# One transformer layer with windowed attention, pooled mixing and 32 routed experts

A Trainium2 kernel in raw Bass, and a series of changes to it. Each change is traced through the code, then its result is given.

The kernel runs one layer over 512 prompt rows and 32 decode rows: attention and pooling branches, a gated merge, an output projection, routing, and then 32 experts. The sync engine streams weights into two alternating buffers and loads 64 sorted rows per expert into `x_rows`, while the pool engine scatters rows and results to DRAM. In the expert phase the tensor engine transposes rows, multiplies by the gate and up weights, transposes the hidden values and multiplies by the down weights, with PSUM banks chosen by the parity of the expert. The vector and scalar engines empty those banks, and a further loop handles items for rows beyond an expert's first 64. No order between engines is automatic: every hand-over between engines, and most between vector instructions, rests on a counted semaphore.

## The inputs

The reference program's inputs, by name, type and shape:

~~~text
x_prompt: float32 [1, 512, 1024]
x_sample: float32 [8, 4, 1024]
cache_k: float32 [1, 8, 128, 2, 64]
cache_v: float32 [1, 8, 128, 2, 64]
state_pool: float32 [1, 8, 15, 1024]
norm_mix_g: float32 [1, 1024]
w_in: float32 [1, 1024, 4352]
q_norm_g: float32 [1, 64]
k_norm_g: float32 [1, 64]
attn_sinks: float32 [1, 16]
w_attn_branch: float32 [1, 1024, 1024]
pool_mix_w: float32 [1, 4, 256, 256]
pool_scale: float32 [1, 1024]
w_pool_branch: float32 [1, 1024, 1024]
w_out: float32 [1, 1024, 1024]
norm_ffn_g: float32 [1, 1024]
w_route_group: float32 [1, 1024, 4]
b_route_group: float32 [1, 4]
w_route_expert: float32 [1, 1024, 32]
b_route_expert: float32 [1, 32]
w_expert_gate: float32 [1, 32, 1024, 512]
w_expert_up: float32 [1, 32, 1024, 512]
w_expert_down: float32 [1, 32, 512, 1024]
~~~

## The kernel

This version passes the check below. Parts that the changes do not touch are left out, as marked.

~~~python
from contextlib import ExitStack
import numpy as np
import concourse.bass as bass
from concourse import mybir
ALU = mybir.AluOpType
ACT = mybir.ActivationFunctionType
AX_X = mybir.AxisListType.X
F32 = mybir.dt.float32
BF16 = mybir.dt.bfloat16
U32 = mybir.dt.uint32
I32 = mybir.dt.int32
P = 128
D = 1024
KD = D // P
SEQ = 512
DEC_B, DEC_S = 8, 4
DEC = DEC_B * DEC_S
T = SEQ + DEC
NT = 5
ROWS = [P, P, P, P, DEC]
HALF = T // 2
PAST_LEN = 2048
HD = 64
NKV, NI = 2, 8
NH = NKV * NI
WIN = 128
POOL_W = (2, 4, 8, 16)
PAST_U = 15
KV_OFF, U_OFF, GA_OFF, GP_OFF = 1024, 1280, 2304, 3328
EPS = 1e-6
NG, EG = 4, 8
NE = NG * EG
DE = 512
JX, JH = D // P, DE // P
C = 64
ROWS_SORTED = 2 * T
NOV = (ROWS_SORTED - 1) // C
XW = D + 8
NSLOT = 2
UNROLL = 2
BIG = 4096.0
MASKED = -1.0e30
UP = 16
USEG = UP + DEC_S
UW = UP + SEQ + DEC_B * USEG
CONST = {}
_at = 0
for _name, _n in (("ident", 128), ("dec_mask", 4 * 160), ("cos", NT * 32), ("sin", NT * 32),
                  ("inv_count", 4 * 16), ("live", NT), ("group_rank", NG), ("expert_rank", EG),
                  ("expert_id", NE), ("row", 1), ("chunk_edge", 8), ("item", NOV), ("strict", NE)):
    CONST[_name] = (_at, _n)
    _at += _n
NCONST = _at
def constants():
    c = np.zeros((P, NCONST), np.float32)
    def put(name, value):
        a, n = CONST[name]
        c[:, a:a + n] = np.asarray(value, np.float32).reshape(-1, n)
    put("ident", np.eye(P))
    m = np.full((P, 4, 160), MASKED, np.float32)
    for row in range(P):
        bb, s = row // 64, row % DEC_S
        for g in range(4):
            m[row, g, s + 1:128] = 0
            first = 128 + (2 * g + bb) * DEC_S
            m[row, g, first:first + s + 1] = 0
    put("dec_mask", m.reshape(P, -1))
    pos = np.zeros((P, NT), np.float32)
    for t in range(4):
        pos[:, t] = t * P + np.arange(P)
    pos[:, 4] = PAST_LEN + np.arange(P) % DEC_S
    inv = (np.float32(10000.0) ** (-np.arange(32, dtype=np.float32) * np.float32(2.0 / HD))).astype(np.float32)
    ang = pos[:, :, None] * inv[None, None, :]
    put("cos", np.cos(ang).reshape(P, -1))
    put("sin", np.sin(ang).reshape(P, -1))
    put("inv_count", np.array([[1.0 / min(w, t + 1) for t in range(16)] for w in POOL_W]).reshape(1, -1))
    live = np.ones((P, NT), np.float32)
    live[DEC:, 4] = 0
    put("live", live)
    put("group_rank", NG - np.arange(NG))
    put("expert_rank", EG - np.arange(EG))
    put("expert_id", np.arange(NE))
    put("row", np.arange(P).reshape(P, 1))
    put("chunk_edge", C * (1 + np.arange(8)))
    put("item", np.arange(NOV))
    return c
def constants_bf16():
    import ml_dtypes
    q, k = np.arange(P)[:, None], np.arange(P)[None, :]
    band = np.concatenate([np.where(k > q, 0, MASKED), np.where(k <= q, 0, MASKED)], axis=1)
    return np.concatenate([np.eye(P), q < k, np.ones((P, P)), band, band], axis=1).astype(ml_dtypes.bfloat16)
def above(eng, sem, value):
    if isinstance(value, int) and value <= 0:
        return
    eng.wait_ge(sem, value)
def build(nc, a, o):
    with ExitStack() as ctx:
        def sb(name, shape, dt=F32):
            return ctx.enter_context(nc.sbuf_tensor(name, shape, dt))
        def sem(name):
            return ctx.enter_context(nc.semaphore(name))
        x = sb("x", [P, NT, D])
        const = sb("const", [P, NCONST])
        cbf = sb("cbf", [P, 3 * P + 512], BF16)
        g_mix = sb("g_mix", [P, KD])
        p_scale = sb("p_scale", [P, KD])
        sinks = sb("sinks", [P, NKV, NI])
        neg_sink = sb("neg_sink", [P, NI, NKV])
        dec_sink = sb("dec_sink", [P, 2])
        eps = sb("eps", [P, 1])
        r_bias = sb("r_bias", [P, NG + NE])
        w_route = sb("w_route", [P, KD, NG + NE])
        stat = sb("stat", [P, 3, NT])
        z_stat = sb("z_stat", [P, 2, 3, 8])
        a_stat = sb("a_stat", [P, 2, 4, 8])
        d_stat = sb("d_stat", [P, 4, 4])
        kT_pad = sb("kT_pad", [P, NKV, T])
        ARENA = 43648
        arena = sb("arena", [P, ARENA])
        def split(v, shape):
            if len(shape) == 1:
                return v
            names = "abcd"[:len(shape)]
            return v.rearrange(f"p ({' '.join(names)}) -> p {' '.join(names)}", **dict(zip(names, shape)))
        def area(at, *shape):
            n = int(np.prod(shape))
            assert at + n <= ARENA
            return split(arena[:, at:at + n], shape)
# ... lines 129 to 136 left out
        WORK = 35456
# ... lines 138 to 163 left out
        R = 22528
# ... lines 165 to 168 left out
        EW = 31104
# ... lines 170 to 175 left out
        PAD_AT = 30760
        OV = 38800
# ... lines 178 to 190 left out
        ps = ctx.enter_context(nc.psum_tensor("ps", [P, 8, 512], F32))
        def cc(name, *shape):
            at, n = CONST[name]
            return split(const[:, at:at + n], shape or (n,))
# ... lines 195 to 197 left out
        sorted_rows = nc.dram_tensor("sorted_rows", (ROWS_SORTED + C, XW), F32, kind="Internal").ap()
        y_dram = nc.dram_tensor("y_dram", (2 * T, D), F32, kind="Internal").ap()
# ... lines 200 to 264 left out
        item_ready = sem("item_ready")
        gu_full = [sem(f"gu_full{s}") for s in range(NSLOT)]
        dn_full = [sem(f"dn_full{s}") for s in range(NSLOT)]
        xr_full = [sem(f"xr_full{s}") for s in range(2)]
        xe_ready = sem("xe_ready")
        xe_taken = sem("xe_taken")
        gu_ready = sem("gu_ready")
        silu_ready = sem("silu_ready")
        hid_ready = sem("hid_ready")
        hidT_ready = sem("hidT_ready")
        hidT_taken = sem("hidT_taken")
        dn_ready = sem("dn_ready")
        y_taken = [sem("y_taken_dve"), sem("y_taken_act")]
        row_own = sem("row_own")
        row_i_ready = sem("row_i_ready")
        y_out = [sem(f"y_out{s}") for s in range(2)]
        passed_pe, passed_pool, passed_sp = (sem(f"passed_{e}") for e in ("pe", "pool", "sp"))
        kv_out = sem("kv_out")
        nu_out = sem("nu_out")
        back_in = [sem(f"back_in{t}") for t in range(NT)]
        fin_ready = sem("fin_ready")
        fin_out = sem("fin_out")
        N_CONST = 10
        w_in = a["w_in"]
        STEPS = (NE - 2) // UNROLL
        def slot(n, *shape):
            return area(w_slot[n % 2], *shape)
        def head_groups():
            for n in range(8):
                b, g = n // 2, n % 2
                yield n, b, 4 * g, (P if b == 0 else 2 * P), ([0] if b == 0 else [b - 1, b])
        turns = [(n, kb, v) for n, b, g, w, tiles in head_groups() for kb in range(len(tiles)) for v in range(NKV)]
        first_turn = [next(k for k, tn in enumerate(turns) if tn[0] == n) for n in range(8)] + [len(turns)]
        assert len(turns) % 2 == 0
        def take_probsT(eng, copy, k):
            eng.wait_ge(pT_ready, k + 1)
            n = turns[k][0] if k < len(turns) else 8 + k - len(turns)
            above(eng, o_ready, n)
            w = 512 if k < len(turns) else 256
            copy(probsT[k % 4][:, 0:w], ps[:, 4 + k % 2, 0:w]).then_inc(pT_taken[k % 2], 1)
        def scratch():
            at = [R]
            def take(*shape):
                n = int(np.prod(shape))
                at[0] += n
                assert at[0] <= R + 2048
                return area(at[0] - n, *shape)
            return take
# ... lines 313 to 324 left out
        def _(sp):
            def k_major(v):
                return v.rearrange("(k p) n -> p k n", p=P)
            sp.dma_start(const[:], a["const"]).then_inc(const_in, 16)
            sp.dma_start(x[:, 0, :], a["x"][0:P, :]).then_inc(x_in[0], 16)
            sp.dma_start(g_mix[:], a["g_mix"]).then_inc(const_in, 16)
            for t in range(1, NT):
                sp.dma_start(x[0:ROWS[t], t, :], a["x"][t * P:t * P + ROWS[t], :]).then_inc(x_in[t], 16)
            sp.dma_start(slot(0, KD, 256), k_major(w_in[:, KV_OFF:U_OFF])).then_inc(w_full[0], 16)
            sp.dma_start(cbf[:], a["cbf"]).then_inc(const_in, 16)
            sp.dma_start(p_scale[:], a["p_scale"]).then_inc(const_in, 16)
            sp.dma_start(g_qk[:, 0, :], a["gq"].partition_broadcast(P)).then_inc(const_in, 16)
            sp.dma_start(g_qk[:, 1, :], a["gk"].partition_broadcast(P)).then_inc(const_in, 16)
            sp.dma_start(sinks[:].rearrange("p v i -> p (v i)"), a["sinks"].partition_broadcast(P)).then_inc(const_in, 16)
            sp.dma_start(dec_sink[:, 0:1], a["dec_sinks"]).then_inc(const_in, 16)
            sp.dma_start(r_bias[:, 0:NG], a["b_group"].partition_broadcast(P)).then_inc(const_in, 16)
            sp.dma_start(r_bias[:, NG:], a["b_expert"].partition_broadcast(P)).then_inc(const_in, 16)
            for g in range(2):
                if g == 1:
                    sp.wait_ge(w_used, 1)
                dst = slot(1 + g, KD, NKV, 256)
                for v in range(NKV):
                    at = v * 512 + g * 256
                    sp.dma_start(dst[:, :, v, :], k_major(w_in[:, at:at + 256])).then_inc(w_full[(1 + g) % 2], 16)
            sp.dma_start(w_route[:, :, 0:NG], k_major(a["w_group"])).then_inc(route_in, 16)
            sp.dma_start(w_route[:, :, NG:], k_major(a["w_expert"])).then_inc(route_in, 16)
# ... lines 351 to 353 left out
            for n in range(3, 5):
                sp.wait_ge(w_used, n - 1)
                at = U_OFF + 512 * (n - 3)
                sp.dma_start(slot(n, KD, 512), k_major(w_in[:, at:at + 512])).then_inc(w_full[n % 2], 16)
            sp.wait_ge(w_used, 4)
            sp.dma_start(slot(5, KD, 256), k_major(a["w_mix"])).then_inc(w_full[1], 16)
            def load_merge(m, s):
                cols = bass.ts(m, P)
                dst = area(w_slot[s], 4, KD, P)
                for j, off in ((0, GA_OFF), (1, GP_OFF)):
                    sp.dma_start(dst[:, j], k_major(w_in[:, off:off + D])[:, :, cols]).then_inc(w_full[s], 16)
                att = a["w_attn"].rearrange("(v i d) n -> v d i n", v=NKV, i=NI)
                for v in range(NKV):
                    sp.dma_start(dst[64 * v:64 * v + 64, 2], att[v][:, :, cols]).then_inc(w_full[s], 16)
                sp.dma_start(dst[:, 3], k_major(a["w_pool"])[:, :, cols]).then_inc(w_full[s], 16)
            sp.wait_ge(w_used, 5)
            load_merge(0, 0)
            sp.wait_ge(w_used, 6)
            load_merge(1, 1)
            sp.wait_ge(o_taken, 12)
            sp.wait_ge(kv_out, 16 * 6)
            sp.wait_ge(nu_out, 16 * 3)
            for kk in range(2):
                sp.dma_start(w_out[:, 4 * kk:4 * kk + 4, :], k_major(a["w_out"])[:, 4 * kk:4 * kk + 4, :])\
                  .then_inc(wo_in, 16)
            with sp.Fori(0, KD // 2 - 1) as it:
                for s in range(2):
                    m = it * 2 + s
                    sp.wait_ge(branch_ready, m * 2 + 2)
                    load_merge(m + 2, s)
            def load_gu(e, s):
                sp.dma_start(w_up[s], a["w_eu"][bass.ds(e, 1)].squeeze(0)).then_inc(gu_full[s], 16)
                sp.dma_start(w_gate[s], a["w_eg"][bass.ds(e, 1)].squeeze(0)).then_inc(gu_full[s], 16)
            def load_down(e, s):
                sp.dma_start(w_down[s], a["w_ed"][bass.ds(e, 1)].squeeze(0)).then_inc(dn_full[s], 16)
            def load_x(first, s):
                sp.dma_start(x_rows[s][0:C, :], sorted_rows[bass.ds(first, C), :]).then_inc(xr_full[s], 16)
            sp.wait_ge(branch_ready, 2 * KD)
            sp.dma_start(g_ffn, a["g_ffn"].partition_broadcast(P)).then_inc(gffn_in, 16)
            for s in range(NSLOT):
                load_gu(s, s)
                if s < NSLOT - 1:
                    load_down(s, s)
            sp.wait_ge(place_ready, 1)
            load_down(NSLOT - 1, NSLOT - 1)
            sp.wait_ge(sorted_out, 16 * 2 * NT)
            sp.wait_ge(pad_out, 32)
            for e in range(3):
                if e > 1:
                    sp.wait_ge(xe_taken, 1)
                load_x(sp.value_load(start_i[0:1, e:e + 1], min_val=0, max_val=ROWS_SORTED), e % 2)
            def follow(e, k, rows_left=True):
                sp.wait_ge(gu_ready, e + 1)
                if rows_left:
                    sp.wait_ge(xe_taken, e + 2)
                    sp.sem_inc(passed_sp, 1)
                    first = sp.value_load(start_i[0:1, bass.ds(e + 3, 1)], min_val=0, max_val=ROWS_SORTED)
                    load_x(first, (k + 1) % 2)
                load_gu(e + NSLOT, k % NSLOT)
                sp.wait_ge(dn_ready, e + 1)
                load_down(e + NSLOT, k % NSLOT)
            with sp.Fori(0, (NE - NSLOT) // UNROLL - 1) as it:
                for k in range(UNROLL):
                    follow(it * UNROLL + k, k)
            for k in range(UNROLL):
                follow(NE - NSLOT - UNROLL + k, k, rows_left=NE - NSLOT - UNROLL + k + 3 < NE)
            sp.wait_ge(item_ready, 1)
            sp.wait_ge(dn_ready, NE)
            n_item = sp.value_load(n_item_i[0:1, 0:1], min_val=0, max_val=NOV)
            with sp.If(n_item > 0):
                with sp.Fori(0, n_item) as i:
                    expert = sp.value_load(item_i[0:1, 0, bass.ds(i, 1)], min_val=0, max_val=NE - 1)
                    first = sp.value_load(item_i[0:1, 1, bass.ds(i, 1)], min_val=0, max_val=ROWS_SORTED)
                    load_x(first, 0)
                    load_gu(expert, 0)
                    load_down(expert, 0)
                    sp.wait_ge(y_out[0], i * 16 + 16 * (NE // 2 + 1))
                    sp.sem_inc(passed_sp, 1)
            for s in range(2):
                sp.wait_ge(y_out[s], 16 * (NE // 2))
            for t in range(NT):
                r = ROWS[t]
                for c in range(2):
                    sp.dma_start(y_back[t][c][0:r, :], y_dram[c * T + t * P:c * T + t * P + r, :])\
# ... lines 438 to 443 left out
        def _(pool):
# ... lines 445 to 469 left out
            pool.wait_ge(pool_own, 1)
            quarters = sorted_rows[ROWS_SORTED:, :].rearrange("c (q n) -> (c q) n", q=4)
            for h in range(2):
                pool.dma_start(quarters[h * P:(h + 1) * P, :], pad).then_inc(pad_out, 16)
            pool.wait_ge(place_ready, 1)
            for t in range(NT):
                r = ROWS[t]
                for c in range(2):
                    pool.indirect_dma_start(
                        out=sorted_rows, out_offset=bass.IndirectOffsetOnAxis(ap=place_i[0:r, t, c:c + 1], axis=0),
                        in_=hn[0:r, t, :], in_offset=None).then_inc(sorted_out, 16)
            def put_y(e, s):
                pool.wait_ge(y_taken[0], e + 1)
                pool.wait_ge(y_taken[1], e + 1)
                pool.wait_ge(row_i_ready, e + 1)
                pool.sem_inc(passed_pool, 1)
                pool.indirect_dma_start(
                    out=y_dram, out_offset=bass.IndirectOffsetOnAxis(ap=row_i[s][0:C, :], axis=0),
                    in_=y_rows[s][0:C, :], in_offset=None, bounds_check=2 * T - 1, oob_is_err=False)\
                    .then_inc(y_out[s], 16)
            with pool.Fori(0, NE // 2) as it:
                for s in range(2):
                    put_y(it * 2 + s, s)
            pool.wait_ge(item_ready, 1)
            n_item = pool.value_load(n_item_i[0:1, 0:1], min_val=0, max_val=NOV)
            with pool.If(n_item > 0):
                with pool.Fori(0, n_item) as i:
                    put_y(i + NE, 0)
        @block.scalar
        def _(act):
            def copy(out, in_):
                return act.activation(out, in_, ACT.Copy)
# ... lines 502 to 531 left out
            def exponentials(n, w):
                act.wait_ge(nmax_ready, n + 1)
                s = n % 2
                pb = split(probs[s][:, 0:8 * w], (4, NKV, w))
                for i in range(4):
                    for v in range(NKV):
                        c = i * NKV + v
                        act.activation(pb[:, i, v, :], ps[:, i, v * w:(v + 1) * w], ACT.Exp,
                                       bias=a_stat[:, s, 0, c:c + 1], accum_out=a_stat[:, s, 1, c:c + 1])
                act.activation(a_stat[:, s, 3, :], a_stat[:, s, 2, :], ACT.Exp).then_inc(exp_ready, 1)
# ... lines 542 to 565 left out
            for m in range(KD):
# ... lines 567 to 570 left out
                ins.then_inc(mix_taken, 1)
            def sigmoids(q, h, first=False):
                act.wait_ge(gates_ready, q + 1)
                if not first:
                    act.wait_ge(merged_ready, q - 1)
                for j in range(2):
                    ins = act.activation(gates[h][j], ps[:, 4 * h + j, 0:HALF], ACT.Sigmoid)
                ins.then_inc(sig_ready, 1)
# ... lines 579 to 583 left out
            def take_hnT(t):
                act.wait_ge(hnT_ready, t + 1)
                above(act, logit_ready, t - 1)
                r = ROWS[t]
                copy(hnT[t % 2][:, 4:8, 0:r], split(ps[:, 5, :], (4, P))[:, :, 0:r]).then_inc(hnT_taken[1], 1)
# ... lines 589 to 603 left out
            def take_hidT(e, s):
                act.wait_ge(hidT_ready, e + 1)
                copy(hidT[s], split(ps[:, 4 + s, 0:JH * C], (JH, C))).then_inc(hidT_taken, 1)
            def do_silu(e, s):
                act.wait_ge(gu_ready, e + 1)
                act.activation(silu[s][0:C, :], ps[64:64 + C, 2 + s, :], ACT.Silu).then_inc(silu_ready, 1)
            def take_y(e, s, before):
                act.wait_ge(dn_ready, e + 1)
                above(act, y_out[s], before * 16)
                copy(y_rows[s][0:C, 512:1024], ps[64:64 + C, 6 + s, :]).then_inc(y_taken[1], 1)
            def step(e, k, half):
                s = k % 2
                take_hidT(e - 1, 1 - s)
                do_silu(e, s)
                take_y(e - 1, 1 - s, half - (1 - s))
# ... lines 619 to 635 left out
        def _(dve):
            own = [0]
            def link(ins):
                own[0] += 1
                ins.then_inc(dve_own, 1)
                dve.wait_ge(dve_own, own[0])
            def over(v, n):
                return v.unsqueeze(2).to_broadcast((v.shape[0], v.shape[1], n))
            def across(v, n):
                return v.unsqueeze(1).to_broadcast((v.shape[0], n, v.shape[1]))
            tt, ts, stt = dve.tensor_tensor, dve.tensor_scalar, dve.scalar_tensor_tensor
            dve.wait_ge(const_in, 16 * N_CONST)
            dve.wait_ge(zeros_set, 3 + KD + 4)
            for c in range(2):
                g = g_qk[:, c, :]
                for half in range(2):
                    own_half, other = slice(32 * half, 32 * half + 32), slice(32 - 32 * half, 64 - 32 * half)
                    tt(rot[:, 2 * c, :, own_half], cc("cos", NT, 32), across(g[:, own_half], NT), ALU.mult)
                    link(tt(rot[:, 2 * c + 1, :, own_half], cc("sin", NT, 32), across(g[:, other], NT), ALU.mult))
                link(ts(rot[:, 2 * c + 1, :, 0:32], rot[:, 2 * c + 1, :, 0:32], -1.0, None, ALU.mult))
            link(ts(neg_sink[:].rearrange("p i v -> p v i"), sinks[:], -1.0, None, ALU.mult))
            link(ts(dec_sink[:, 1:2], dec_sink[:, 0:1], -1.0, None, ALU.mult))
            for t in range(NT + 1):
                if t < NT:
                    r = ROWS[t]
                    dve.wait_ge(root_ready, t + 1)
                    above(dve, xsT_ready, t - 1)
                    link(dve.reciprocal(stat[0:r, 2, t:t + 1], stat[0:r, 1, t:t + 1]))
                    ts(xs[t % 2][0:r, :], x[0:r, t, :], stat[0:r, 2, t:t + 1], None, ALU.mult).then_inc(xs_ready, 1)
                if t > 0:
                    r, at = ROWS[t - 1], (t - 1) * P
# ... lines 667 to 743 left out
            def maxima(n, i0, w):
                s = n % 2
                dve.wait_ge(s_ready, n + 1)
                link(dve.tensor_reduce(split(a_stat[:, s, 0, :], (4, NKV)), ps[:, 0:4, 0:2 * w].rearrange("p i (v k) -> p i v k", v=NKV),
                                       AX_X, ALU.max, negate=True))
                ns = neg_sink[:, i0:i0 + 4, :].rearrange("p i v -> p (i v)")
                link(tt(a_stat[:, s, 0, :], a_stat[:, s, 0, :], ns, ALU.min))
                tt(a_stat[:, s, 2, :], a_stat[:, s, 0, :], ns, ALU.subtract).then_inc(nmax_ready, 1)
            def normalise(n, w):
                s = n % 2
                dve.wait_ge(exp_ready, n + 1)
                link(tt(a_stat[:, s, 1, :], a_stat[:, s, 1, :], a_stat[:, s, 3, :], ALU.add))
                link(dve.reciprocal(a_stat[:, s, 1, :], a_stat[:, s, 1, :]))
                for c in range(8):
                    v = probs[s][:, c * w:(c + 1) * w]
                    ins = ts(v, v, a_stat[:, s, 1, c:c + 1], None, ALU.mult)
                ins.then_inc(p_ready, 1)
# ... lines 761 to 774 left out
            link(ts(d_stat[:, 0, :], d_stat[:, 0, :], dec_sink[:, 1:2], None, ALU.min))
            ts(d_stat[:, 2, :], d_stat[:, 0, :], dec_sink[:, 0:1], None, ALU.add).then_inc(nmax_ready, 1)
            dve.wait_ge(exp_ready, 9)
            link(tt(d_stat[:, 1, :], d_stat[:, 1, :], d_stat[:, 3, :], ALU.add))
# ... lines 779 to 785 left out
            def merge(m, q, h):
                dve.wait_ge(sig_ready, q + 1)
                dve.wait_ge(branch_ready, q + 1)
                for j in range(2):
                    tt(gated[h][j], gates[h][j], ps[:, 4 * h + 2 + j, 0:HALF], ALU.mult).then_inc(gated_own, 1)
                dve.wait_ge(gated_own, q * 2 + 2)
                out = mergedT[:, bass.ds(m, 1), h * HALF:(h + 1) * HALF].squeeze(1)
                tt(out, gated[h][0], gated[h][1], ALU.add).then_inc(merged_ready, 1)
# ... lines 794 to 796 left out
            def take_hnT(t):
                dve.wait_ge(hnT_ready, t + 1)
                above(dve, logit_ready, t - 1)
                r = ROWS[t]
                dve.tensor_copy(hnT[t % 2][:, 0:4, 0:r], split(ps[:, 4, :], (4, P))[:, :, 0:r])\
                   .then_inc(hnT_taken[0], 1)
# ... lines 803 to 821 left out
            def first_hot(hot, values, best, rank, tmp, n):
                link(tt(tmp, values, over(best, n), ALU.is_equal))
                link(tt(tmp, tmp, across(rank, NT), ALU.mult))
                link(dve.tensor_reduce(w_second, tmp, AX_X, ALU.max))
                link(tt(hot, tmp, over(w_second, n), ALU.is_equal))
# ... lines 827 to 834 left out
            link(dve.tensor_reduce(e_max1, picked, AX_X, ALU.max))
            first_hot(e_hot1, picked, e_max1, cc("expert_rank"), e_tmp, EG)
            link(stt(picked, e_hot1, -3.0e38, picked, ALU.mult, ALU.add))
            link(dve.tensor_reduce(e_max2, picked, AX_X, ALU.max))
            tt(e_diff, e_max2, e_max1, ALU.subtract).then_inc(diff_ready, 1)
            first_hot(e_hot2, picked, e_max2, cc("expert_rank"), e_tmp, EG)
            for g in range(NG):
                cols = slice(g * EG, (g + 1) * EG)
                tt(hot1[:, :, cols], e_hot1, g_hot[:, :, g:g + 1].to_broadcast((P, NT, EG)), ALU.mult)
                ins = tt(hot2[:, :, cols], e_hot2, g_hot[:, :, g:g + 1].to_broadcast((P, NT, EG)), ALU.mult)
            link(ins)
            link(tt(wide, hot1, hot2, ALU.add))
            tt(one_hot_bf[:], wide, over(cc("live"), NE), ALU.mult).then_inc(choice_ready, 1)
            dve.wait_ge(choice_ready, 1)
            for c, hot in ((0, hot1), (1, hot2)):
                link(tt(wide, hot, across(cc("expert_id"), NT), ALU.mult))
                link(dve.tensor_reduce(hn[:, :, D + 1 + 2 * c:D + 2 + 2 * c], wide, AX_X, ALU.add))
            dve.wait_ge(gexp_ready, 2)
            link(dve.tensor_reduce(g_share, g_exp, AX_X, ALU.add))
            link(dve.reciprocal(g_share, g_share))
            link(ts(w_second, e_exp, 1.0, None, ALU.add))
            link(dve.reciprocal(w_second, w_second))
            link(tt(w_first, g_share, w_second, ALU.mult))
# ... lines 858 to 863 left out
            def exclusive_sum(out, v, cum):
                link(dve.memset(cum[0][:, 0:NE], 0.0))
                link(dve.memset(cum[1][:, 0:NE], 0.0))
                link(dve.tensor_copy(cum[0][:, NE:], v))
                n, s = 1, 0
                while n < NE:
                    link(tt(cum[1 - s][:, NE:], cum[s][:, NE:], cum[s][:, NE - n:2 * NE - n], ALU.add))
                    n, s = 2 * n, 1 - s
                link(tt(out, cum[s][:, NE:], v, ALU.subtract))
# ... lines 873 to 881 left out
            dve.tensor_copy(place_i[:, :, 0:1], vec[0].unsqueeze(2))
            dve.tensor_copy(place_i[:, :, 1:2], vec[1].unsqueeze(2)).then_inc(place_ready, 1)
            def row_chain(n):
                dve.wait_ge(row_own, n)
            def take_x(e, s, full):
                dve.wait_ge(xr_full[s], full)
                dve.tensor_copy(row_meta[s][0:C, :], x_rows[s][0:C, D:D + 5]).then_inc(row_own, 1)
                dve.wait_ge(xe_ready, e + 1)
                dve.tensor_copy(xT[s], split(ps[:, s, :], (JX, C))).then_inc(xe_taken, 1)
            N_ROW = 8
            def weights(e, s, expert):
                m, t = row_meta[s][0:C, :], row_tmp[0:C, :]
                row_chain(e * N_ROW + 1)
                ts(t[:, 0:1], m[:, 1:2], expert, m[:, 2:3], ALU.is_equal, ALU.mult).then_inc(row_own, 1)
                ts(t[:, 1:2], m[:, 3:4], expert, m[:, 4:5], ALU.is_equal, ALU.mult).then_inc(row_own, 1)
                row_chain(e * N_ROW + 3)
                tt(row_w[s][0:C, :], t[:, 0:1], t[:, 1:2], ALU.add).then_inc(row_own, 1)
                row_chain(e * N_ROW + 4)
            def hidden(e, s):
                dve.wait_ge(silu_ready, e + 1)
                stt(hid[s][0:C, :], ps[0:C, 2 + s, :], row_w[s][0:C, :], silu[s][0:C, :], ALU.mult, ALU.mult)\
                    .then_inc(hid_ready, 1)
            def targets(e, s, expert, left, before):
                m, t = row_meta[s][0:C, :], row_tmp[0:C, :]
                ts(t[:, 2:3], m[:, 3:4], expert, float(T), ALU.is_equal, ALU.mult).then_inc(row_own, 1)
                ts(t[:, 3:4], cc("row")[0:C, :], left, None, ALU.is_lt).then_inc(row_own, 1)
                row_chain(e * N_ROW + 6)
                tt(t[:, 4:5], m[:, 0:1], t[:, 2:3], ALU.add).then_inc(row_own, 1)
                row_chain(e * N_ROW + 7)
                stt(t[:, 5:6], t[:, 4:5], -BIG, t[:, 3:4], ALU.add, ALU.mult).then_inc(row_own, 1)
                row_chain(e * N_ROW + 8)
                above(dve, y_out[s], before * 16)
                ts(row_i[s][0:C, :], t[:, 5:6], BIG, None, ALU.add).then_inc(row_i_ready, 1)
            def take_y(e, s, before):
                dve.wait_ge(dn_ready, e + 1)
                above(dve, y_out[s], before * 16)
                dve.tensor_copy(y_rows[s][0:C, 0:512], ps[0:C, 6 + s, :]).then_inc(y_taken[0], 1)
            def column(table, e):
                return table[0:C, e:e + 1] if isinstance(e, int) else table[0:C, bass.ds(e, 1)]
            def step(e, k, half, last=False):
                s = k % 2
                weights(e, s, column(cc("expert_id"), e))
                hidden(e, s)
                targets(e, s, column(cc("expert_id"), e), column(count[:], e), half)
                if not last:
                    take_x(e + 1, 1 - s, (half + 1 + s) * 16)
                if not isinstance(e, int) or e > 0:
                    take_y(e - 1, 1 - s, half - (1 - s))
            def list_items():
                at = [OV]
                def take(*shape):
                    n = int(np.prod(shape))
                    at[0] += n
                    return area(at[0] - n, *shape)
# ... lines 936 to 986 left out
        def _(pe):
            mm, transpose = pe.matmul, pe.transpose
            pe.wait_ge(const_in, 16 * N_CONST)
            for t in range(NT):
                r = ROWS[t]
# ... lines 992 to 997 left out
            def rotT(n):
# ... lines 999 to 1004 left out
                if u == 0:
                    transpose(ps[:, n % 2, 0:r], k_rows[0:r, t, :], ident[0:r, 0:r]).then_inc(rotT_ready, 1)
                    return
                for i in range(4):
                    ins = transpose(ps[:, n % 2, i * P:i * P + r], q_rows[n % 2][0:r, i * P:(i + 1) * P], ident[0:r, 0:r])
                ins.then_inc(rotT_ready, 1)
            for n in range(3 * NT):
                u, t = n // NT, n % NT
                r, w, bank = ROWS[t], (256 if u == 0 else 512), 4 + n % 4
                if t == 0:
                    pe.wait_ge(w_full[u % 2], (16, 32, 48)[u])
                if u == 0:
                    pe.wait_ge(hT_ready, t + 1)
# ... lines 1018 to 1029 left out
            for m in range(KD):
                ins = transpose(ps[:, 2 + m // 4, (m % 4) * P:(m % 4) * P + DEC_B * PAST_U],
                                past_u[0:DEC_B * PAST_U, m * P:(m + 1) * P], ident[0:DEC_B * PAST_U, 0:DEC_B * PAST_U])
            ins.then_inc(pastT_ready, 1)
            pe.wait_ge(cache_in, 32)
            pe.wait_ge(z_taken, 3 * NT)
            for b in range(DEC_B):
                ins = transpose(ps[:, 4 + b // 4, (b % 4) * P:(b % 4 + 1) * P], kc_rows[:, b, :], ident)
            ins.then_inc(kcT_ready, 1)
            for m in range(KD):
                n = 3 + m // 4
                if m % 4 == 0:
                    pe.wait_ge(w_full[n % 2], (48, 64)[m // 4])
                if m == 0:
                    pe.wait_ge(rotT_taken, 3 * NT)
                if m == 1:
                    pe.wait_ge(pastT_taken, 1)
                if m == 2:
                    pe.wait_ge(kcT_taken, 1)
                above(pe, u_taken, m - 3)
                for h in range(2):
                    for k in range(KD):
# ... lines 1052 to 1069 left out
            def probsT_turn(n, k, kb, v, w):
                above(pe, pT_taken[k % 2], k // 2)
                pb = split(probs[n % 2][:, 0:8 * w], (4, NKV, w))
                for i in range(4):
                    ins = transpose(ps[:, 4 + k % 2, i * P:(i + 1) * P], pb[:, i, v, kb * P:(kb + 1) * P], ident)
                ins.then_inc(pT_ready, 1)
# ... lines 1076 to 1122 left out
            ins.then_inc(nu_ready, 1)
            pe.wait_ge(w_full[1], 64)
            pe.wait_ge(pooled_ready, 4)
            pe.wait_ge(pT_taken[0], len(turns) // 2 + 2)
# ... lines 1127 to 1140 left out
            def merge(q, h, s):
                w = area(w_slot[s], 4, KD, P)
                for j, src in enumerate((hT, hT, attnT, mixedT)):
                    for k in range(KD):
                        ins = mm(ps[:, 4 * h + j, 0:HALF], w[:, j, k, :], src[:, k, h * HALF:(h + 1) * HALF],
                                 start=k == 0, stop=k == KD - 1)
                    if j == 1:
                        ins.then_inc(gates_ready, 1)
                ins.then_inc(branch_ready, 1)
            for s in range(2):
                pe.wait_ge(w_full[s], 64 + 80)
                for h in range(2):
                    above(pe, merged_ready, 2 * s + h - 1)
                    merge(2 * s + h, h, s)
            with pe.Fori(1, KD // 2) as it:
                for s in range(2):
                    pe.wait_ge(w_full[s], it * 80 + (64 + 80))
                    for h in range(2):
                        pe.wait_ge(merged_ready, it * 4 + (2 * s + h - 1))
                        merge(it * 4 + (2 * s + h), h, s)
            def rows_out(t):
                r, bank = ROWS[t], 2 * (t % 2)
                above(pe, x2_ready, t - 1)
                for c in range(2):
                    for k in range(KD):
                        ins = mm(ps[0:r, bank + c, :], mergedT[:, k, t * P:t * P + r], w_out[:, k, c * 512:(c + 1) * 512],
                                 start=k == 0, stop=k == KD - 1)
                ins.then_inc(out_ready, 1)
            def rows_T(t):
                r = ROWS[t]
                pe.wait_ge(hn_ready, t + 1)
                for s in range(2):
                    above(pe, hnT_taken[s], t)
                for k in range(KD):
                    ins = transpose(ps[:, 4 + k // 4, (k % 4) * P:(k % 4) * P + r], hn[0:r, t, k * P:(k + 1) * P],
                                    ident[0:r, 0:r])
                ins.then_inc(hnT_ready, 1)
            def route(t):
                r = ROWS[t]
                for s in range(2):
                    pe.wait_ge(hnT_taken[s], t + 1)
                for k in range(KD):
                    ins = mm(ps[0:r, 6, t * 36:(t + 1) * 36], hnT[t % 2][:, k, 0:r], w_route[:, k, :],
                             start=k == 0, stop=k == KD - 1)
                ins.then_inc(logit_ready, 1)
# ... lines 1186 to 1195 left out
            route(NT - 1)
            pe.wait_ge(choice_ready, 1)
            for t in range(NT):
                for j in range(t + 1):
                    mm(ps[:, 7, t * NE:(t + 1) * NE], before_bf if j == t else ones_bf, one_hot_bf[:, j, :],
                       start=j == 0, stop=j == t)
            for t in range(NT):
                ins = mm(ps[:, 7, 256:256 + NE], ones_bf, one_hot_bf[:, t, :], start=t == 0, stop=t == NT - 1)
            ins.then_inc(count_ready, 1)
            def before_transposing(sem, value):
                pe.wait_ge(sem, value)
                pe.sem_inc(passed_pe, 1)
            def turn_x(e, s, full):
                before_transposing(xr_full[s], full)
                rows = x_rows[s][0:C, 0:D].rearrange("c (p j) -> c j p", j=JX)
                for j in range(JX):
                    ins = transpose(ps[:, s, j * C:(j + 1) * C], rows[:, j, :], ident[0:C, 0:C])
                ins.then_inc(xe_ready, 1)
            def gate_up(e, s, ring, full):
                pe.wait_ge(xe_taken, e + 1)
                pe.wait_ge(gu_full[ring], full)
                for j in range(JX):
                    mm(ps[0:C, 2 + s, :], xT[s][:, j, :], w_up[ring][:, j, :], start=j == 0, stop=j == JX - 1)
                    ins = mm(ps[64:64 + C, 2 + s, :], xT[s][:, j, :], w_gate[ring][:, j, :], start=j == 0, stop=j == JX - 1)
                ins.then_inc(gu_ready, 1)
            def turn_hid(e, s):
                before_transposing(hid_ready, e + 1)
                rows = hid[s][0:C, :].rearrange("c (p j) -> c j p", j=JH)
                for j in range(JH):
                    ins = transpose(ps[:, 4 + s, j * C:(j + 1) * C], rows[:, j, :], ident[0:C, 0:C])
                ins.then_inc(hidT_ready, 1)
            def down(e, s, ring, full):
                pe.wait_ge(hidT_taken, e + 1)
                pe.wait_ge(dn_full[ring], full)
                for q in range(2):
                    above(pe, y_taken[q], e - 1)
                for j in range(JH):
                    for q in range(2):
                        ins = mm(ps[64 * q:64 * q + C, 6 + s, :], hidT[s][:, j, :], w_down[ring][:, j, 512 * q:512 * q + 512],
                                 start=j == 0, stop=j == JH - 1)
                ins.then_inc(dn_ready, 1)
            def step(e, k, half, turn, last=False):
                s = k % 2
                if not last:
                    turn_x(e + 1, 1 - s, (half + 1 + s) * 16)
                ring, before = k % NSLOT, (k - 1) % NSLOT
                if not isinstance(e, int) or e > 0:
                    turn_hid(e - 1, 1 - s)
                gate_up(e, s, ring, (turn + 1) * 32)
                if not isinstance(e, int) or e > 0:
                    down(e - 1, 1 - s, before, (turn + 1 - (1 if ring == 0 else 0)) * 16)
# ... lines 1247 to 1266 left out
def kernel(x_prompt, x_sample, cache_k, cache_v, state_pool, norm_mix_g, w_in, q_norm_g, k_norm_g, attn_sinks,
           w_attn_branch, pool_mix_w, pool_scale, w_pool_branch, w_out, norm_ffn_g, w_route_group,
           b_route_group, w_route_expert, b_route_expert, w_expert_gate, w_expert_up, w_expert_down):
    import concourse.bacc as bacc
    from concourse.bass_utils import run_bass_kernel_spmd
    f = np.asarray
    arrays = {
        "x": np.concatenate([f(x_prompt).reshape(SEQ, D), f(x_sample).reshape(DEC, D)]),
        "cache_k": f(cache_k).reshape(DEC_B, WIN, P), "cache_v": f(cache_v).reshape(DEC_B, WIN, P),
        "state": f(state_pool).reshape(DEC_B, PAST_U, D),
        "g_mix": f(norm_mix_g).reshape(KD, P).T, "w_in": f(w_in)[0], "gq": f(q_norm_g)[0], "gk": f(k_norm_g)[0],
        "sinks": f(attn_sinks)[0],
        "dec_sinks": np.tile(np.repeat(f(attn_sinks)[0], DEC_S), 2).reshape(P, 1),
        "w_attn": f(w_attn_branch)[0], "w_mix": f(pool_mix_w).reshape(D, 256), "p_scale": f(pool_scale).reshape(KD, P).T,
        "w_pool": f(w_pool_branch)[0], "w_out": f(w_out)[0], "g_ffn": f(norm_ffn_g)[0],
        "w_group": f(w_route_group)[0], "b_group": f(b_route_group)[0],
        "w_expert": f(w_route_expert)[0], "b_expert": f(b_route_expert)[0],
        "w_eg": f(w_expert_gate)[0], "w_eu": f(w_expert_up)[0], "w_ed": f(w_expert_down)[0],
        "const": constants(), "cbf": constants_bf16(),
    }
    outs = {"y": (T, D), "kp": (WIN, P), "vp": (WIN, P), "up": (PAST_U, D),
            "ks": (DEC_B, WIN, P), "vs": (DEC_B, WIN, P), "us": (DEC_B, PAST_U, D)}
    nc = bacc.Bacc("TRN2", target_bir_lowering=False, num_devices=1)
    a, o = {}, {}
    for name, v in arrays.items():
        arrays[name] = v = np.ascontiguousarray(v)
        a[name] = nc.dram_tensor(f"in_{name}", v.shape, mybir.dt.from_np(v.dtype), kind="ExternalInput").ap()
    for name, shape in outs.items():
        o[name] = nc.dram_tensor(f"out_{name}", shape, F32, kind="ExternalOutput").ap()
# ... lines 1296 to 1306 left out
~~~

## The check

Each version is built for the chip and then run in the instruction-level simulator with its race detector on. The run must end, and the outputs must be finite and agree with the reference within bounds. A version can fail by a data race (a PSUM bank conflict among them), a semaphore race, a deadlock, NaN or inf, wrong values, a read of memory that it has not written, or a refusal by the build. The simulator fills memory that was never written with NaN and refuses most reads of bytes that still belong to an earlier tile.

## Change 1, to the kernel above

This one passes the check and is taken as given; some later changes start from it.

~~~diff
--- before.py
+++ after.py
@@ -428,7 +428,6 @@
                     load_gu(expert, 0)
                     load_down(expert, 0)
                     sp.wait_ge(y_out[0], i * 16 + 16 * (NE // 2 + 1))
-                    sp.sem_inc(passed_sp, 1)
             for s in range(2):
                 sp.wait_ge(y_out[s], 16 * (NE // 2))
             for t in range(NT):
~~~

## Change 2, on top of change 1

~~~diff
--- before.py
+++ after.py
@@ -278,7 +278,6 @@
         row_own = sem("row_own")
         row_i_ready = sem("row_i_ready")
         y_out = [sem(f"y_out{s}") for s in range(2)]
-        passed_pe, passed_pool, passed_sp = (sem(f"passed_{e}") for e in ("pe", "pool", "sp"))
         kv_out = sem("kv_out")
         nu_out = sem("nu_out")
         back_in = [sem(f"back_in{t}") for t in range(NT)]
@@ -358,6 +357,7 @@
             sp.wait_ge(w_used, 4)
             sp.dma_start(slot(5, KD, 256), k_major(a["w_mix"])).then_inc(w_full[1], 16)
             def load_merge(m, s):
+                sp.wait_ge(w_used, 4)
                 cols = bass.ts(m, P)
                 dst = area(w_slot[s], 4, KD, P)
                 for j, off in ((0, GA_OFF), (1, GP_OFF)):
@@ -382,9 +382,11 @@
                     sp.wait_ge(branch_ready, m * 2 + 2)
                     load_merge(m + 2, s)
             def load_gu(e, s):
+                sp.wait_ge(branch_ready, 2 * KD)
                 sp.dma_start(w_up[s], a["w_eu"][bass.ds(e, 1)].squeeze(0)).then_inc(gu_full[s], 16)
                 sp.dma_start(w_gate[s], a["w_eg"][bass.ds(e, 1)].squeeze(0)).then_inc(gu_full[s], 16)
             def load_down(e, s):
+                sp.wait_ge(branch_ready, 2 * KD)
                 sp.dma_start(w_down[s], a["w_ed"][bass.ds(e, 1)].squeeze(0)).then_inc(dn_full[s], 16)
             def load_x(first, s):
                 sp.dma_start(x_rows[s][0:C, :], sorted_rows[bass.ds(first, C), :]).then_inc(xr_full[s], 16)
@@ -398,25 +400,17 @@
             load_down(NSLOT - 1, NSLOT - 1)
             sp.wait_ge(sorted_out, 16 * 2 * NT)
             sp.wait_ge(pad_out, 32)
-            for e in range(3):
-                if e > 1:
-                    sp.wait_ge(xe_taken, 1)
-                load_x(sp.value_load(start_i[0:1, e:e + 1], min_val=0, max_val=ROWS_SORTED), e % 2)
-            def follow(e, k, rows_left=True):
-                sp.wait_ge(gu_ready, e + 1)
-                if rows_left:
-                    sp.wait_ge(xe_taken, e + 2)
-                    sp.sem_inc(passed_sp, 1)
-                    first = sp.value_load(start_i[0:1, bass.ds(e + 3, 1)], min_val=0, max_val=ROWS_SORTED)
-                    load_x(first, (k + 1) % 2)
-                load_gu(e + NSLOT, k % NSLOT)
-                sp.wait_ge(dn_ready, e + 1)
-                load_down(e + NSLOT, k % NSLOT)
-            with sp.Fori(0, (NE - NSLOT) // UNROLL - 1) as it:
+            for e in range(2):
+                load_x(sp.value_load(start_i[0:1, e:e + 1], min_val=0, max_val=ROWS_SORTED), e)
+            with sp.Fori(0, (NE - NSLOT) // UNROLL) as it:
                 for k in range(UNROLL):
-                    follow(it * UNROLL + k, k)
-            for k in range(UNROLL):
-                follow(NE - NSLOT - UNROLL + k, k, rows_left=NE - NSLOT - UNROLL + k + 3 < NE)
+                    e = it * UNROLL + k
+                    sp.wait_ge(gu_ready, e + 1)
+                    load_gu(e + NSLOT, k % NSLOT)
+                    sp.wait_ge(xe_taken, e + 1)
+                    load_x(sp.value_load(start_i[0:1, bass.ds(e + 2, 1)], min_val=0, max_val=ROWS_SORTED), k % 2)
+                    sp.wait_ge(dn_ready, e + 1)
+                    load_down(e + NSLOT, k % NSLOT)
             sp.wait_ge(item_ready, 1)
             sp.wait_ge(dn_ready, NE)
             n_item = sp.value_load(n_item_i[0:1, 0:1], min_val=0, max_val=NOV)
@@ -481,7 +475,7 @@
                 pool.wait_ge(y_taken[0], e + 1)
                 pool.wait_ge(y_taken[1], e + 1)
                 pool.wait_ge(row_i_ready, e + 1)
-                pool.sem_inc(passed_pool, 1)
+                pool.wait_ge(place_ready, 1)
                 pool.indirect_dma_start(
                     out=y_dram, out_offset=bass.IndirectOffsetOnAxis(ap=row_i[s][0:C, :], axis=0),
                     in_=y_rows[s][0:C, :], in_offset=None, bounds_check=2 * T - 1, oob_is_err=False)\
@@ -844,7 +838,6 @@
             link(ins)
             link(tt(wide, hot1, hot2, ALU.add))
             tt(one_hot_bf[:], wide, over(cc("live"), NE), ALU.mult).then_inc(choice_ready, 1)
-            dve.wait_ge(choice_ready, 1)
             for c, hot in ((0, hot1), (1, hot2)):
                 link(tt(wide, hot, across(cc("expert_id"), NT), ALU.mult))
                 link(dve.tensor_reduce(hn[:, :, D + 1 + 2 * c:D + 2 + 2 * c], wide, AX_X, ALU.add))
@@ -1201,11 +1194,10 @@
             for t in range(NT):
                 ins = mm(ps[:, 7, 256:256 + NE], ones_bf, one_hot_bf[:, t, :], start=t == 0, stop=t == NT - 1)
             ins.then_inc(count_ready, 1)
-            def before_transposing(sem, value):
-                pe.wait_ge(sem, value)
-                pe.sem_inc(passed_pe, 1)
             def turn_x(e, s, full):
-                before_transposing(xr_full[s], full)
+                pe.wait_ge(xr_full[s], full)
+                above(pe, xe_taken, e - 1)
+                pe.wait_ge(place_ready, 1)
                 rows = x_rows[s][0:C, 0:D].rearrange("c (p j) -> c j p", j=JX)
                 for j in range(JX):
                     ins = transpose(ps[:, s, j * C:(j + 1) * C], rows[:, j, :], ident[0:C, 0:C])
@@ -1218,7 +1210,8 @@
                     ins = mm(ps[64:64 + C, 2 + s, :], xT[s][:, j, :], w_gate[ring][:, j, :], start=j == 0, stop=j == JX - 1)
                 ins.then_inc(gu_ready, 1)
             def turn_hid(e, s):
-                before_transposing(hid_ready, e + 1)
+                pe.wait_ge(hid_ready, e + 1)
+                pe.wait_ge(place_ready, 1)
                 rows = hid[s][0:C, :].rearrange("c (p j) -> c j p", j=JH)
                 for j in range(JH):
                     ins = transpose(ps[:, 4 + s, j * C:(j + 1) * C], rows[:, j, :], ident[0:C, 0:C])
~~~

The change removes the `passed_*` semaphores and the vector engine's `choice_ready` wait, rewrites the sync engine's expert loop and adds waits on `w_used`, `branch_ready`, `xe_taken` and `place_ready`. Two things are to be checked: whether `load_x` overwrites `x_rows[k % 2]` only after its readers finish, and whether the `one_hot_bf` instruction's read of `wide` is ordered before the next write of `wide`.

In the rewritten loop `e` is `it * UNROLL + k`, so row `e` sits in `x_rows[k % 2]`. `take_x` counts `xe_taken` with its copy into `xT[s]`, which stands behind the `row_meta` copy on the same queue and behind `xe_ready`, set by the last transpose. `sp.wait_ge(xe_taken, e + 1)` therefore finds row `e`'s readers finished, and `load_x` for row `e + 2` is safe.

`tt(one_hot_bf[:], wide, over(cc("live"), NE), ALU.mult)` reads all 160 columns of `wide`. It is not wrapped in `link`: it increments `choice_ready`, and `dve_own` does not count it. The next vector instruction is `link(tt(wide, hot, across(cc("expert_id"), NT), ALU.mult))`, which writes the same 160 columns.

The last wait in front of that write belongs to `link(tt(wide, hot1, hot2, ALU.add))`, and it covers nothing later than the add. With `dve.wait_ge(choice_ready, 1)` gone, nothing waits for the read to end. The Trainium skill's page "VectorE: DVE Perf Modes" says that a following instruction that is not held starts before the pipe has emptied, so program order does not supply the missing order. The write races with the read.

Verdict: it fails with a data race.

Result: the version failed with a data race.

~~~text
RaceCondition: Single-core race (core 0)
WRITE(arena) without proper synchronization with prior op READ(arena) which is DVE instruction #439, but this WRITE is only synchronized with DVE instructions through #438.
Prior Instruction I-1749 : DVE TensorTensor wait:S[dve_own]>=141 out=[dt.bfloat16@one_hot_bf_set:[[160, 128], [1, 160]]] in=[dt.float32@arena_set+22958:[[43648, 128], [1, 160]], dt.float32@const_set+1152:[[1258, 128], [1, 5], [0, 32]]] op=AluOpType.mult  update:S[choice_ready]++1
Current Instruction I-1750 : DVE TensorTensor out=[dt.float32@arena_set+22958:[[43648, 128], [1, 160]]] in=[dt.float32@arena_set+23118:[[43648, 128], [1, 160]], dt.float32@const_set+1169:[[1258, 128], [0, 5], [1, 32]]] op=AluOpType.mult  update:S[dve_own]++1
~~~

## Change 3, to the kernel above

~~~diff
--- before.py
+++ after.py
@@ -1202,11 +1202,9 @@
             for t in range(NT):
                 ins = mm(ps[:, 7, 256:256 + NE], ones_bf, one_hot_bf[:, t, :], start=t == 0, stop=t == NT - 1)
             ins.then_inc(count_ready, 1)
-            def before_transposing(sem, value):
-                pe.wait_ge(sem, value)
-                pe.sem_inc(passed_pe, 1)
             def turn_x(e, s, full):
-                before_transposing(xr_full[s], full)
+                pe.wait_ge(xr_full[s], full)
+                above(pe, xe_taken, e - 1)
                 rows = x_rows[s][0:C, 0:D].rearrange("c (p j) -> c j p", j=JX)
                 for j in range(JX):
                     ins = transpose(ps[:, s, j * C:(j + 1) * C], rows[:, j, :], ident[0:C, 0:C])
@@ -1219,7 +1217,7 @@
                     ins = mm(ps[64:64 + C, 2 + s, :], xT[s][:, j, :], w_gate[ring][:, j, :], start=j == 0, stop=j == JX - 1)
                 ins.then_inc(gu_ready, 1)
             def turn_hid(e, s):
-                before_transposing(hid_ready, e + 1)
+                pe.wait_ge(hid_ready, e + 1)
                 rows = hid[s][0:C, :].rearrange("c (p j) -> c j p", j=JH)
                 for j in range(JH):
                     ins = transpose(ps[:, 4 + s, j * C:(j + 1) * C], rows[:, j, :], ident[0:C, 0:C])
~~~

The change removes `before_transposing` with its `passed_pe` increment, waits directly in `turn_x` and `turn_hid`, and adds an `xe_taken` wait to `turn_x`. Two things are to be checked: whether the `xr_full[s]` and `hid_ready` waits hold back the transposes' reads of `x_rows[s]` and `hid[s]`, and whether `xe_taken` at `e - 1` is reachable and protects `ps[:, s]`.

`step` calls `turn_x(e + 1, 1 - s, (half + 1 + s) * 16)`. With `e` equal to 2 * `half` + `s`, row `e + 1` is load number `half + 1 + s` into its slot, and each load adds 16, so the wait on `xr_full[s]` covers exactly that row. A slot's next load follows `xe_taken` for its present row, so two loads never share the count in flight. `hidden` adds one to `hid_ready` per expert, after writing `hid[s]`, and `turn_hid` asks for `e + 1`. Both waits stand before their transposes. The dropped `passed_pe` increment came after those waits, and no printed wait names it.

`turn_x(e, s)` fills 8 * 64 = 512 columns, the whole bank `ps[:, s]`. In the expert steps the bank's previous row is `e - 2`, whose copy into `xT[s]` brings `xe_taken` to `e - 1`, so the new wait protects the bank.

It is also reachable. In `step(e)` the call is for `e + 1` and asks for `e`. The preceding step's `gate_up(e - 1)` already waited for `xe_taken` at `e`, so the new wait never blocks.

Verdict: it passes the check.

Result: the version passed the check.

## Change 4, on top of change 1

~~~diff
--- before.py
+++ after.py
@@ -398,25 +398,17 @@
             load_down(NSLOT - 1, NSLOT - 1)
             sp.wait_ge(sorted_out, 16 * 2 * NT)
             sp.wait_ge(pad_out, 32)
-            for e in range(3):
-                if e > 1:
-                    sp.wait_ge(xe_taken, 1)
-                load_x(sp.value_load(start_i[0:1, e:e + 1], min_val=0, max_val=ROWS_SORTED), e % 2)
-            def follow(e, k, rows_left=True):
-                sp.wait_ge(gu_ready, e + 1)
-                if rows_left:
-                    sp.wait_ge(xe_taken, e + 2)
-                    sp.sem_inc(passed_sp, 1)
-                    first = sp.value_load(start_i[0:1, bass.ds(e + 3, 1)], min_val=0, max_val=ROWS_SORTED)
-                    load_x(first, (k + 1) % 2)
-                load_gu(e + NSLOT, k % NSLOT)
-                sp.wait_ge(dn_ready, e + 1)
-                load_down(e + NSLOT, k % NSLOT)
-            with sp.Fori(0, (NE - NSLOT) // UNROLL - 1) as it:
+            for e in range(2):
+                load_x(sp.value_load(start_i[0:1, e:e + 1], min_val=0, max_val=ROWS_SORTED), e)
+            with sp.Fori(0, (NE - NSLOT) // UNROLL) as it:
                 for k in range(UNROLL):
-                    follow(it * UNROLL + k, k)
-            for k in range(UNROLL):
-                follow(NE - NSLOT - UNROLL + k, k, rows_left=NE - NSLOT - UNROLL + k + 3 < NE)
+                    e = it * UNROLL + k
+                    sp.wait_ge(gu_ready, e + 1)
+                    load_gu(e + NSLOT, k % NSLOT)
+                    sp.wait_ge(xe_taken, e + 1)
+                    load_x(sp.value_load(start_i[0:1, bass.ds(e + 2, 1)], min_val=0, max_val=ROWS_SORTED), k % 2)
+                    sp.wait_ge(dn_ready, e + 1)
+                    load_down(e + NSLOT, k % NSLOT)
             sp.wait_ge(item_ready, 1)
             sp.wait_ge(dn_ready, NE)
             n_item = sp.value_load(n_item_i[0:1, 0:1], min_val=0, max_val=NOV)
~~~

The change replaces `follow` and its three initial row loads with two initial loads and one loop that refills weights and rows for `e + 2`, without `passed_sp`. Two things are to be checked: whether `xe_taken` at `e + 1` means all readers of `x_rows[k % 2]` are done before `load_x`, and whether the order of waits lets the sync and tensor engines always advance.

`e` is `it * UNROLL + k`, so row `e` lives in `x_rows[k % 2]`. Its readers are the transposes in `turn_x` and the `row_meta` copy in `take_x`. The last transpose sets `xe_ready`; `take_x` waits for it at `e + 1`, then copies into `xT[s]` and adds one to `xe_taken`. The Trainium skill's page "TensorE: Matmul & The Clock Gate" calls the vector queue strict FIFO, so the `row_meta` copy, issued ahead of that copy, has read its input by then; the old `follow` relied on the same order. `xe_taken` at `e + 1` covers both readers. Two initial loads and 15 * 2 more make 32 rows, with last index 31.

For progress, `gate_up(e)` itself waits for `xe_taken` at `e + 1`, so after `gu_ready` the sync engine's `xe_taken` wait is already met. Its `dn_ready` wait needs `down(e)` in the tensor engine's step `e + 1`. Ahead of it stand `turn_x(e + 2)`, whose row load was just issued, and `gate_up(e + 1)`, whose weights came one iteration earlier. The weights of `down(e)` came two iterations earlier. The initial loads supply the first two experts, so both engines advance.

Verdict: it passes the check.

Result: the version passed the check.
